# A change to a kernel

A Trainium2 kernel in Tile. Each change is traced through the code before it is run; then its result is given, and at the end why.

## The inputs

From the reference program:

~~~python
D_MODEL = 1024
BATCH = 1
SEQ = 256
DEPTH = 1
DEC_BATCH = 8
DEC_SEQ = 4
PAST_LEN = 1024
PAGE_SIZE = 128
D_PLE = 256
A_GROUPS = 4
A_WIDTH = 128
A_CHUNK = 128
A_DIM = A_GROUPS * A_WIDTH
B_HEADS = 8
B_HEAD_DIM = 64
B_DIM = B_HEADS * B_HEAD_DIM
MOBA_BLOCK = 256
MOBA_TOPK = 3
Q_BLOCK = 64
D_FF = 4 * D_MODEL
IN_DIM = 2 * A_DIM + 3 * B_DIM
EPS = 1e-6
kernel_name = "hymba_gmlp_moba_decode_step"
_drawn_inputs = setup_inputs
def setup_inputs(seed: int = 0) -> dict:
    key = jax.random.key(seed)
    ks = jax.random.split(key, 24)
    n_pages = PAST_LEN // PAGE_SIZE
    n_used = DEC_BATCH * n_pages
    n_pool = n_used + (n_used + 3) // 4
    f32 = jnp.float32
    nrm = lambda k, shp, sc: jax.random.normal(k, shp, f32) * sc
    gain = lambda k, shp: 1.0 + 0.05 * jax.random.normal(k, shp, f32)
    page_table = jax.random.permutation(ks[6], n_pool)[:n_used].reshape(DEC_BATCH, n_pages).astype(jnp.int32)
    return {
        "x_prompt": nrm(ks[0], (BATCH, SEQ, D_MODEL), 1.0),
        "x_sample": nrm(ks[1], (DEC_BATCH, DEC_SEQ, D_MODEL), 1.0),
        "p_prompt": nrm(ks[2], (DEPTH, BATCH, SEQ, D_PLE), 1.0),
        "p_sample": nrm(ks[3], (DEPTH, DEC_BATCH, DEC_SEQ, D_PLE), 1.0),
        "cache_k": nrm(ks[4], (DEPTH, n_pool, PAGE_SIZE, B_HEADS, B_HEAD_DIM), 1.0),
        "cache_v": nrm(ks[5], (DEPTH, n_pool, PAGE_SIZE, B_HEADS, B_HEAD_DIM), 1.0),
        "page_table": page_table,
        "ln1": gain(ks[7], (DEPTH, D_MODEL)),
        "w_in": nrm(ks[8], (DEPTH, D_MODEL, IN_DIM), D_MODEL ** -0.5),
        "a_v_norm": gain(ks[9], (DEPTH, A_GROUPS, A_WIDTH)),
        "a_ws": nrm(ks[10], (DEPTH, A_GROUPS, A_CHUNK, A_CHUNK), A_CHUNK ** -0.5),
        "a_bs": gain(ks[11], (DEPTH, A_GROUPS, A_CHUNK)),
        "q_norm": gain(ks[12], (DEPTH, B_HEAD_DIM)),
        "k_norm": gain(ks[13], (DEPTH, B_HEAD_DIM)),
        "w_out": nrm(ks[14], (DEPTH, A_DIM + B_DIM, D_MODEL), (A_DIM + B_DIM) ** -0.5),
        "ln2": gain(ks[15], (DEPTH, D_MODEL)),
        "w_up": nrm(ks[16], (DEPTH, D_MODEL, D_FF), D_MODEL ** -0.5),
        "w_down": nrm(ks[17], (DEPTH, D_FF, D_MODEL), D_FF ** -0.5),
        "ln3": gain(ks[18], (DEPTH, D_MODEL)),
        "w_ple_gate": nrm(ks[19], (DEPTH, D_MODEL, D_MODEL), D_MODEL ** -0.5),
        "w_ple_proj": nrm(ks[20], (DEPTH, D_PLE, D_MODEL), D_PLE ** -0.5),
        "ple_norm": gain(ks[21], (DEPTH, D_MODEL)),
    }
def setup_inputs(seed=0):
    import zlib
    import numpy as np
    out = dict(_drawn_inputs(seed))
    spreads = {}
    factors = {'a_bs': 2.705, 'q_norm': 8.0, 'ln3': 8.0, 'ple_norm': 3.587}
    for name, (base, spread) in spreads.items():
        noise = np.random.default_rng([zlib.crc32(name.encode()), seed]).standard_normal(out[name].shape)
        drawn = base * np.exp(spread * noise) if base else spread * noise
        out[name] = __import__('jax').numpy.asarray(drawn.astype(out[name].dtype))
    for name, factor in factors.items():
        out[name] = (out[name] * factor).astype(out[name].dtype)
    return out
~~~

## The kernel

This version passes the check below. Lines that stand in the diff are not repeated here, as marked.

~~~python
from contextlib import ExitStack
import concourse.bass as bass
import concourse.tile as tile
from concourse import mybir
from concourse._compat import with_exitstack
F32 = mybir.dt.float32
F32R = mybir.dt.float32r
I32 = mybir.dt.int32
AF = mybir.ActivationFunctionType
OP = mybir.AluOpType
AX = mybir.AxisListType
N = 288
NP = 256
NS = 32
D = 1024
EPS = 1e-6
SCALE = 0.125
NEG = -1e30
NRAW = 4
NHI = 3
# ... lines 21 to 29 stand in the diff
                     y_o, k_o, v_o, s_o):
    nc = tc.nc
    ctx.enter_context(tc.manual_schedule())
    pe, act, dve, pool, sp = nc.tensor, nc.scalar, nc.vector, nc.gpsimd, nc.sync
    sb = ctx.enter_context(tc.tile_pool(name="sb", bufs=1))
    ps = ctx.enter_context(tc.tile_pool(name="ps", bufs=1, space=bass.MemoryType.PSUM))
    uid = [0]
    def stile(shape, tag, bufs=1, dt=F32):
        uid[0] += 1
        return sb.tile(shape, dt, name=f"{tag}_{uid[0]}", tag=tag, bufs=bufs)
    def ptile(tag, bufs):
        uid[0] += 1
        return ps.tile([128, 512], F32, name=f"{tag}_{uid[0]}", tag=tag, bufs=bufs)
    def mm_ps():
        return ptile("mm", 3)
    def misc_ps():
        return ptile("misc", 3)
    def s_ps():
        return ptile("S", 2)
    def tmp():
        return stile([128, N], "tmp", 6)
    pt_sb = stile([1, 64], "pt", dt=I32)
    vec_sb = stile([128, 38], "vec")
    cst = stile([128, 604], "const")
    aws_sb = stile([128, 4, 128], "aws")
    abd_sb = stile([NS, 4, NS], "abd")
    abs_sb = stile([128, 4, 128], "abs")
    ones = stile([128, 128], "ones")
    eps = stile([128, 1], "eps")
    pool.dma_start(pt_sb, pt)
# ... lines 60 to 65 stand in the diff
    plen = lambda k: vec_sb[:, 24 + k:25 + k]
    avn = lambda k: vec_sb[:, 32 + k:33 + k]
    qng = vec_sb[:, 36:37]
    kng = vec_sb[:, 37:38]
    ident = cst[:, 0:128]
    cmask = cst[:, 128:256]
    blk = cst[:, 256:384]
    omask = cst[:, 384:448]
    hmask = cst[:, 448:456]
    sel = cst[:, 456:472]
    iota = cst[:, 472:476]
    tri = cst[:, 476:604]
    h = stile([128, 8, N], "h")
    e = stile([128, 8, N], "e")
    T1 = stile([128, 4 * N], "T1")
# ... lines 81 to 112 stand in the diff
        pe.matmul(out, lhsT=wl, rhs=xh, start=False, stop=stop)
    def split(dh, dl, src, scale=None):
        if scale is None:
            act.activation(dh, src, AF.Copy)
            dve.tensor_tensor(dl, src, dh.bitcast(F32), OP.subtract)
# ... lines 118 to 315 stand in the diff
            pp = slice(64 * hh, 64 * hh + 64)
            p = misc_ps()
            S.append(p)
            tp = (64 * hh, 0)
            pe.matmul(p[:, 0:128], lhsT=qn[pp, j, 0:128], rhs=kn[pp, j, 0:128], start=True, stop=False,
                      tile_position=tp)
            pe.matmul(p[:, 0:128], lhsT=ident, rhs=cmask, start=False, stop=True)
# ... lines 323 to 328 stand in the diff
        for hh in range(2):
            dve.tensor_reduce(mx[:, 2 * hh:2 * hh + 1], S[hh][:, 0:128], AX.X, OP.max)
            dve.tensor_reduce(mx[:, 2 * hh + 1:2 * hh + 2], S[hh][:, 256:512], AX.X, OP.max)
        dve.tensor_scalar(mx, mx, -SCALE, None, op0=OP.mult)
        for hh in range(2):
            act.activation(P[hh][:, 0:128], S[hh][:, 0:128], AF.Exp, bias=mx[:, 2 * hh:2 * hh + 1], scale=SCALE,
# ... lines 335 to 387 stand in the diff
        c0 = 256 * (n % 2)
        for j in range(4):
            for b in range(4):
                q0 = 256 * j + 128 * g + 32 * b
# ... lines 392 to 404 stand in the diff
        b5 = stile([128, 5], "b5", 2)
        dve.tensor_reduce(s1[:, 0:1], bs, AX.X, OP.min)
        dve.scalar_tensor_tensor(w4, bs, s1[:, 0:1], iota, OP.is_le, OP.mult)
        dve.tensor_reduce(s1[:, 1:2], w4, AX.X, OP.max)
        dve.tensor_scalar(b5[:, 0:4], w4, s1[:, 1:2], NEG, op0=OP.is_equal, op1=OP.mult)
        dve.memset(b5[:, 4:5], 0.0)
        dve.tensor_tensor(bm, bm, b5, OP.add)
        dve.tensor_reduce(s1[:, 2:3], bm, AX.X, OP.max)
        dve.tensor_scalar(b5, b5, s1[:, 2:3], SCALE, op0=OP.subtract, op1=OP.mult)
        sm = stile([128, 5], "sm", 2)
        for n in range(4):
# ... lines 416 to 442 stand in the diff
                pe.matmul(st["O"][32 * b:32 * b + 32, :], lhsT=PT[0:NS, 1024 + 32 * b:1056 + 32 * b], rhs=vn_s,
                          start=True, stop=False, tile_position=(0, 32 * b))
        O = st["O"]
        for j in range(2):
            for b in range(4):
                c = 128 * (2 * n + j) + 32 * b
# ... lines 449 to 484 stand in the diff
            act.activation(st["acc"], h[:, m], AF.Square)
# ... lines 486 to 526 stand in the diff
        hid += [t[:, 2 * N * i:2 * N * i + 2 * N] for i in range(7)]
    for nm in ("T5", "T6"):
# ... lines 529 to 589 stand in the diff
    i = np.arange(128)
    c[:, 0:128] = np.eye(128)
    c[:, 128:256] = np.where(i[None, :] <= i[:, None], 0.0, NEG)
    c[:, 256:384] = (i[:, None] // 64 == i[None, :] // 64)
    b4, q = i // 32, (i % 32) // 8
    for g in range(2):
        key = np.arange(32)
        ok = (key[None, :] // 4 == (4 * g + b4)[:, None]) & (key[None, :] % 4 <= q[:, None])
        c[:, 384 + 32 * g:416 + 32 * g] = np.where(ok, 0.0, NEG)
    c[:, 448:456] = (i[:, None] % 8 == np.arange(8)[None, :])
    c[:, 456:472] = (i[:, None] // 8 == np.arange(16)[None, :])
    c[:, 472:476] = np.arange(1, 5)[None, :]
    c[:, 476:604] = (i[:, None] <= i[None, :])
    return c
def kernel(x_prompt, x_sample, p_prompt, p_sample, cache_k, cache_v, page_table,
           ln1, w_in, a_v_norm, a_ws, a_bs, q_norm, k_norm, w_out,
           ln2, w_up, w_down, ln3, w_ple_gate, w_ple_proj, ple_norm):
    import numpy as np
    import concourse.bacc as _bacc
    from concourse.bass_utils import run_bass_kernel_spmd as _run
    A = lambda a: np.asarray(a)
    x = np.concatenate([A(x_prompt).reshape(NP, D), A(x_sample).reshape(NS, D)])
    p = np.concatenate([A(p_prompt).reshape(NP, 256), A(p_sample).reshape(NS, 256)])
    feat = lambda a: a.T.reshape(-1, 128, N).transpose(1, 0, 2)
    def chunks(m, kt, nf):
        a = A(m)
        a = a.reshape(a.shape[0] // (128 * kt), kt, 128, a.shape[1] // nf, nf)
        return a.transpose(3, 0, 2, 1, 4).reshape(-1, 128, 1024)
    wi = A(w_in)[0]
    cols = [wi[:, s:s + 512] for s in (1024, 1536, 2048, 512, 0)]
    wo = A(w_out)[0]
    wall = np.concatenate(
        [chunks(A(w_ple_proj)[0], 2, 512)] + [chunks(c, 8, 128) for c in cols]
        + [chunks(wo[:512], 4, 256), chunks(wo[512:], 4, 256), chunks(A(w_up)[0], 8, 128),
           chunks(A(w_down)[0], 8, 128), chunks(A(w_ple_gate)[0], 8, 128)])
    kc = A(cache_k)[0].reshape(NPOOL, 128, 4, 2, 64).transpose(0, 3, 4, 2, 1).reshape(NPOOL, 128, 512)
    vc = A(cache_v)[0].reshape(NPOOL, 128, 512)
    c8 = lambda a: A(a).reshape(-1, 128).T
    vec = np.concatenate([c8(ln1), c8(ln2), c8(ln3), c8(ple_norm), A(a_v_norm)[0].T,
                          np.tile(A(q_norm)[0], 2)[:, None], np.tile(A(k_norm)[0], 2)[:, None]], axis=1)
    ws = A(a_ws)[0]
    aws = ws.transpose(2, 0, 1)
    abd = np.zeros((8, 4, 4, 8, 4), np.float32)
    for b in range(8):
        abd[b, :, :, b, :] = ws[:, :4, :4].transpose(2, 0, 1)
    ins = {
        "w": wall, "xT": feat(x), "pT": feat(p), "kT": kc, "vP": vc,
        "pt": A(page_table).reshape(1, 64), "vec": vec, "const": _constants(),
        "aws": aws, "abd": abd.reshape(NS, 4, NS), "abs": A(a_bs)[0],
    }
    ins = {k: np.ascontiguousarray(v) for k, v in ins.items()}
    outs = {"y_o": (128, 8, N), "k_o": (128, 4, N), "v_o": (128, 4, N), "s_o": (128, 4, NS)}
    nc = _bacc.Bacc("TRN2", target_bir_lowering=False, num_devices=1)
    args = [nc.dram_tensor(k, v.shape, mybir.dt.from_np(v.dtype), kind="ExternalInput").ap() for k, v in ins.items()]
    args += [nc.dram_tensor(k, s, F32, kind="ExternalOutput").ap() for k, s in outs.items()]
    with tile.TileContext(nc) as tc:
        tile_decode_step(tc, *args)
    r = _run(nc, [ins], core_ids=[0]).results[0]
    tok = lambda a: np.ascontiguousarray(np.asarray(a).transpose(2, 1, 0).reshape(a.shape[2], -1))
    y, k, v, s = (tok(r[n]) for n in outs)
    return (y[:NP].reshape(1, NP, D), y[NP:].reshape(8, 4, D),
            k[:NP].reshape(1, 1, NP, 8, 64), v[:NP].reshape(1, 1, NP, 8, 64),
            k[NP:].reshape(1, 8, 4, 8, 64), v[NP:].reshape(1, 8, 4, 8, 64),
            s.reshape(1, 8, 4, 4, 128))
~~~

## The check

Each version is built for the chip and then run in the instruction-level simulator with its race detector on. The run must end, and the outputs must be finite and agree with the reference within bounds. A version can fail by a data race, a semaphore race, a deadlock, NaN or inf, wrong values, a read of memory that it has not written, or a refusal by the build. The simulator fills memory that was never written with NaN and refuses most reads of bytes that still belong to an earlier tile. Tile gives a tile its slot at its first write; tiles of one tag take their slots in the order in which the code first writes them, while other ready work may be reordered; a deadlock over slots is found when the kernel is built. The race detector takes semaphore waits and drains, with what follows from them, as order. Queue order serves between TensorE's matmuls and transposes, except in the row-tile case below; on another engine it does not order a compute instruction's write after an earlier compute instruction's read, whatever the distance. It also counts as data races, when nothing orders them, two engines on one PSUM bank and 32-partition quadrant, reads included; two matmuls from different row tiles of one tiling mode into one bank and quadrant; and two Pool instructions in which different Q7 cores both read or both write the same 16 partitions, the cores being counted from each operand's start partition. A wait on an engine's compute instruction covers its earlier compute instructions. Most reads of SBUF or PSUM bytes last written under another tensor's name are refused, padding included.

## Change 1, to the kernel above

~~~diff
--- before.py
+++ after.py
@@ -21,9 +21,10 @@
 NKV = 4
 N_IN = 20
 NPOOL = 80
+POOL_PAGES = (1, 4, 7)
 ORDER = (
-    "w w w w w w w w w K w w w K w w w K w w w K w w V w w V G G V G G V "
-    "K A K A K A K A V V V o o V o o O O O O"
+    "p p q l q q l m q k l k K k k v K v v v K a a a K a u u V u u V G G V G G V "
+    "A K A K A K A K o o V V V V o o O O O O"
 ).split()
 @with_exitstack
 def tile_decode_step(ctx: ExitStack, tc: tile.TileContext, w, xT, pT, kT, vP, pt, vec, const, aws, abd, abs_,
@@ -60,6 +61,8 @@
     pool.dma_start(vec_sb, vec)
     dve.memset(ones, 1.0)
     dve.memset(eps, EPS)
+    heps = stile([128, 1], "heps")
+    dve.memset(heps, -0.5 * EPS)
     ln1 = lambda k: vec_sb[:, k:k + 1]
     ln2 = lambda k: vec_sb[:, 8 + k:9 + k]
     ln3 = lambda k: vec_sb[:, 16 + k:17 + k]
@@ -81,32 +84,79 @@
     Qbd = stile([128, 4 * N], "T6")
     pool.memset(Qbd, 0.0)
     Qb = Qbd[:, :1024].rearrange("p (j b q h) -> p j b q h", j=4, b=8, q=4, h=8)
+    NW = w.shape[0]
     raw, hi, lo = {}, {}, {}
-    def load_w(c):
-        if c >= w.shape[0]:
+    def load_w(c, parts=1):
+        if c >= NW:
             return
         raw[c] = stile([128, 1024], "raw", NRAW)
-        sp.dma_start(raw[c], w[c])
-    def split_w(c):
-        if c >= w.shape[0] or c in hi:
+        n = 1024 // parts
+        for i in range(parts):
+            sp.dma_start(raw[c][:, n * i:n * i + n], w[c][:, n * i:n * i + n])
+    def split_hi(c, a=0, b=1024):
+        if c >= NW:
             return
-        hi[c] = stile([128, 1024], "hi", NHI, F32R)
-        act.activation(hi[c], raw[c], AF.Copy)
-        lo[c] = stile([128, 1024], "lo", NHI, F32R)
-        dve.tensor_tensor(lo[c], raw[c], hi[c].bitcast(F32), OP.subtract)
+        if a == 0:
+            hi[c] = stile([128, 1024], "hi", NHI, F32R)
+        act.activation(hi[c][:, a:b], raw[c][:, a:b], AF.Copy)
+    def split_lo(c, a=0, b=1024):
+        if c >= NW:
+            return
+        if a == 0:
+            lo[c] = stile([128, 1024], "lo", NHI, F32R)
+        dve.tensor_tensor(lo[c][:, a:b], raw[c][:, a:b], hi[c][:, a:b].bitcast(F32), OP.subtract)
     kvt = {}
     def load_kv(t):
         if t >= 16:
             return
         kvt[t] = stile([128, 4096], "kv", NKV)
-        kind, g, n = (t // 4) % 2, t // 8, t % 4
+        g, kind, n = t // 8, (t // 4) % 2, t % 4
         for i in range(8):
             b4, j = i // 2, i % 2
-            eng = pool if i in (1, 4, 7) else sp
+            eng = pool if i in POOL_PAGES else sp
             idx = (4 * g + b4) * 8 + 2 * n + j
             page = eng.value_load(pt_sb[0:1, idx:idx + 1], min_val=0, max_val=NPOOL - 1)
             src = (vP if kind else kT)[bass.ds(page, 1)].rearrange("o p f -> p (o f)")
             eng.dma_start(kvt[t][:, 512 * i:512 * (i + 1)], src)
+    pending = []
+    def advance(entry):
+        r = next(entry[1], None)
+        if r is not None:
+            pending.append([r, entry[1]])
+    def start(gen):
+        advance([0, gen])
+    def due(first):
+        if first:
+            for q in pending:
+                q[0] -= 1
+        while True:
+            q = next((q for q in pending if (q[0] == 0)), None)
+            if q is None:
+                return
+            pending.remove(q)
+            r = next(q[1], None)
+            if r is not None:
+                pending.append([r if r else -0.5, q[1]])
+    def step(unit=None, weights=None):
+        if weights is not None:
+            split_hi(weights + 2)
+        for q in pending:
+            q[0] = 0 if q[0] == -0.5 else q[0]
+        due(True)
+        if unit is not None:
+            r = next(unit, None)
+            if r is not None:
+                pending.append([r, unit])
+        if weights is not None:
+            split_lo(weights + 2)
+            load_w(weights + 2 + NRAW)
+        for q in pending:
+            if q[0] == -0.5:
+                q[0] = 0
+        due(False)
+    def drain():
+        while pending:
+            step()
     def mm3(out, wh, wl, xh, xl, start, stop):
         pe.matmul(out, lhsT=wh, rhs=xh, start=start, stop=False)
         pe.matmul(out, lhsT=wh, rhs=xl, start=False, stop=False)
@@ -118,198 +168,200 @@
         else:
             act.activation(dh, src, AF.Copy, scale=scale)
             dve.scalar_tensor_tensor(dl, src, scale, dh.bitcast(F32), OP.mult, OP.subtract)
-    def rstd_of(ssum, scale, rows=N):
-        s = tmp()
-        act.activation(s, ssum, AF.Sqrt, bias=eps, scale=scale)
-        return s
     def stat(src, lhsT):
         p = misc_ps()
         pe.matmul(p[:, :N], lhsT=lhsT, rhs=src, start=True, stop=True)
         return p[:, :N]
-    def rstd_full(acc):
-        p = stat(acc, ones)
-        s = rstd_of(p, 1.0 / D)
-        r = stile([128, N], "rs", 2)
-        dve.reciprocal(r, s)
-        return r
-    pend = []
-    def later(n, fn):
-        pend.append([n, fn])
-    def pump():
-        for q in pend:
-            q[0] -= 1
-        while True:
-            ready = [q for q in pend if q[0] <= 0]
-            if not ready:
-                break
-            q = ready[0]
-            pend.remove(q)
-            q[1]()
+    def rsqrt_act(ss, count):
+        y, v, y2 = tmp(), tmp(), tmp()
+        act.activation(y, ss, AF.Abs_reciprocal_sqrt, bias=eps, scale=1.0 / count)
+        act.activation(v, ss, AF.Identity, bias=heps, scale=-0.5 / count)
+        act.activation(y2, y, AF.Square)
+        return y, v, y2
+    def rsqrt_dve(r, y, v, y2):
+        dve.tensor_tensor(v, v, y2, OP.mult)
+        dve.scalar_tensor_tensor(r, v, 1.5, y, OP.add, OP.mult)
+    def g_rstd(name, acc):
+        t = rsqrt_act(stat(acc, ones), D)
+        yield 0
+        st[name] = stile([128, N], "rs", 2)
+        rsqrt_dve(st[name], *t)
+    st = {}
+    def k8(c, A, B, p=None):
+        p = mm_ps() if p is None else p
+        for k in range(8):
+            s = slice(128 * k, 128 * k + 128)
+            mm3(p[:, :N], hi[c][:, s], lo[c][:, s], A[:, k], B[:, k], k == 0, k == 7)
+        return p[:, :N]
     p_sb = stile([128, 2, N], "T5")
     sp.dma_start(p_sb, pT)
-    load_w(0)
+    load_w(0, 2)
+    load_w(1)
     sp.dma_start(h[:, 0:4], xT[:, 0:4])
+    load_w(2)
     sp.dma_start(h[:, 4:8], xT[:, 4:8])
-    for c in range(1, NRAW):
-        load_w(c)
+    load_w(3)
     pool.dma_start(cst, const)
-    pool.dma_start(aws_sb, aws)
-    pool.dma_start(abd_sb, abd)
-    pool.dma_start(abs_sb, abs_.partition_broadcast(128))
-    for t in range(NKV):
-        load_kv(t)
+    load_kv(0)
     ph = T1[:, :2 * N].bitcast(F32R).rearrange("p (k n) -> p k n", k=2)
     pl = T1[:, 2 * N:].bitcast(F32R).rearrange("p (k n) -> p k n", k=2)
     split(ph, pl, p_sb)
-    split_w(0)
-    load_w(NRAW)
-    split_w(1)
-    load_w(NRAW + 1)
+    for i in range(2):
+        split_hi(0, 512 * i, 512 * i + 512)
+        split_lo(0, 512 * i, 512 * i + 512)
+    load_w(4)
+    split_hi(1)
+    split_lo(1)
+    load_w(5)
     Ah = stile([128, 8, N], "Ah", dt=F32R)
     Al = stile([128, 8, N], "Al", dt=F32R)
     sqx = [stile([128, 4, N], "T2"), stile([128, 4, N], "T3")]
-    for k in range(8):
-        split(Ah[:, k], Al[:, k], h[:, k], ln1(k))
     xacc = [tmp(), tmp()]
-    for i in range(2):
+    def x_split(i):
+        for k in range(4 * i, 4 * i + 4):
+            split(Ah[:, k], Al[:, k], h[:, k], ln1(k))
+    def x_stat(i):
         act.activation(sqx[i], h[:, 4 * i:4 * i + 4], AF.Square)
         dve.tensor_reduce(xacc[i], sqx[i].rearrange("p k n -> p n k"), AX.X, OP.add)
-    dve.tensor_tensor(xacc[0], xacc[0], xacc[1], OP.add)
-    st = {}
-    def mask_aws():
-        dve.tensor_tensor(aws_sb, aws_sb, tri[:, None, :].to_broadcast([128, 4, 128]), OP.mult)
-        dve.tensor_tensor(abd_sb, abd_sb, tri[0:NS, None, 0:NS].to_broadcast([NS, 4, NS]), OP.mult)
-    wn = [0]
-    def k8(c, A, B):
-        p = mm_ps()
-        H, L = hi[c], lo[c]
-        for k in range(8):
-            s = slice(128 * k, 128 * k + 128)
-            mm3(p[:, :N], H[:, s], L[:, s], A[:, k], B[:, k], k == 0, k == 7)
-        return p[:, :N]
-    eacc = stile([128, N], "acc", 1)
-    def u_ple(c):
-        H, L = hi[c], lo[c]
+    x_split(0)
+    def u_p(c):
         for j in range(4):
             m = 4 * c + j
             p = mm_ps()
             for k in range(2):
                 s = slice(512 * k + 128 * j, 512 * k + 128 * j + 128)
-                mm3(p[:, :N], H[:, s], L[:, s], ph[:, k], pl[:, k], k == 0, k == 1)
+                mm3(p[:, :N], hi[c][:, s], lo[c][:, s], ph[:, k], pl[:, k], k == 0, k == 1)
             act.activation(e[:, m], p[:, :N], AF.Copy)
-            if m == 0:
-                dve.tensor_tensor(eacc, e[:, m], e[:, m], OP.mult)
-            else:
-                q = tmp()
-                act.activation(q, p[:, :N], AF.Square)
-                dve.tensor_tensor(eacc, eacc, q, OP.add)
+        x_split(1) if c == 0 else None
+        yield 1
+        x_stat(c)
         if c == 1:
-            def fin():
-                r = rstd_full(eacc)
-                def fin2():
-                    for m in range(8):
-                        dve.scalar_tensor_tensor(e[:, m], e[:, m], plen(m), r, OP.mult, OP.mult)
-                later(6, fin2)
-            later(7, fin)
-            later(1, lambda: st.__setitem__("r1", rstd_full(xacc[0])))
-    def norm_later(dst, sq, lhsT, scale, g, n=1, then=None):
-        def f():
-            p = stat(sq, lhsT)
-            s = rstd_of(p, scale)
-            r = tmp()
-            dve.reciprocal(r, s)
-            dve.scalar_tensor_tensor(dst, dst, g, r, OP.mult, OP.mult)
-            if then:
-                then()
-        later(n, f)
-    def new(name, tag):
-        st[name] = stile([128, 4, N], tag)
-        return st[name]
-    def q_done():
-        qn = st["q"]
-        for j in range(4):
+            dve.tensor_tensor(xacc[0], xacc[0], xacc[1], OP.add)
+            yield 1
+            t = rsqrt_act(stat(xacc[0], ones), D)
+            yield 0
+            st["r1"] = stile([128, N], "rs", 2)
+            rsqrt_dve(st["r1"], *t)
+    def g_embed():
+        acc = stile([128, N], "eacc")
+        act.activation(acc, e[:, 0], AF.Square)
+        for m in range(1, 8):
+            yield 1
+            q = tmp()
+            act.activation(q, e[:, m], AF.Square)
+            dve.tensor_tensor(acc, acc, q, OP.add)
+        yield 1
+        t = rsqrt_act(stat(acc, ones), D)
+        yield 0
+        r = stile([128, N], "rs", 2)
+        rsqrt_dve(r, *t)
+        for m in range(8):
+            yield 1
+            dve.scalar_tensor_tensor(e[:, m], e[:, m], plen(m), r, OP.mult, OP.mult)
+    def in_tile(c, name, tag):
+        j = (c - 2) % 4
+        if j == 0:
+            st[name] = stile([128, 4, N], tag)
+        return j, st[name][:, j]
+    def u_qk(c, name, tag, g):
+        p = k8(c, Ah, Al, s_ps() if c in (2, 3) else None)
+        yield 2 if c == 2 else 1
+        j, dst = in_tile(c, name, tag)
+        dve.tensor_tensor(dst, p, st["r1"], OP.mult)
+        sq = tmp()
+        act.activation(sq, dst, AF.Square)
+        yield 1
+        t = rsqrt_act(stat(sq, blk), 64)
+        yield 0
+        r = tmp()
+        rsqrt_dve(r, *t)
+        dve.scalar_tensor_tensor(dst, dst, g, r, OP.mult, OP.mult)
+        if name == "q":
             for hh in range(2):
                 pp = slice(64 * hh, 64 * hh + 64)
-                src = qn[pp, j, NP:N].rearrange("p (b q) -> p b q", b=8)
-                (dve if hh else pool).tensor_copy(Qb[pp, j, :, :, 2 * j + hh], src)
-    def k_done():
-        act.dma_start(k_o, st["k"])
+                src = dst[pp, NP:N].rearrange("p (b q) -> p b q", b=8)
+                if hh:
+                    act.activation(Qb[pp, j, :, :, 2 * j + hh], src, AF.Copy)
+                else:
+                    dve.tensor_copy(Qb[pp, j, :, :, 2 * j + hh], src)
+        elif j == 3:
+            yield 2
+            act.dma_start(k_o, st["k"])
     def nat(src, dst_p, dst_s):
         p = misc_ps()
         for c in range(2):
             pe.transpose(p[:, 128 * c:128 * c + 128], src[:, 128 * c:128 * c + 128], ident)
         pe.transpose(p[0:NS, 256:384], src[:, NP:N], ident)
         act.activation(dst_p, p[:, 0:256].rearrange("p (c f) -> p c f", c=2), AF.Copy)
-        dve.tensor_copy(dst_s, p[0:NS, 256:384])
+        act.activation(dst_s, p[0:NS, 256:384], AF.Copy)
     vn_p = stile([128, 2, 512], "vnp")
     vn_s = stile([NS, 512], "vns")
-    def u_in(c):
-        i = c - 2
-        grp, j = i // 4, i % 4
+    def u_v(c):
         p = k8(c, Ah, Al)
-        name = "qkvau"[grp]
-        if j == 0:
-            new(name, ["T2", "T3", "T4", "T5", "T1"][grp])
-        dst = st[name][:, j]
-        def evac():
-            dve.tensor_tensor(dst, p, st["r1"], OP.mult)
-            if grp < 2:
-                q = tmp()
-                act.activation(q, dst, AF.Square)
-                then = None
-                if j == 3:
-                    then = q_done if grp == 0 else k_done
-                norm_later(dst, q, blk, 1.0 / 64, qng if grp == 0 else kng, 1, then)
-            elif grp == 2:
-                f = slice(128 * j, 128 * j + 128)
-                later(1, lambda: nat(dst, vn_p[:, :, f], vn_s[:, f]))
-                if j == 3:
-                    act.dma_start(v_o, st["v"])
-            else:
-                act.activation(dst, dst, AF.Gelu_apprx_tanh)
-                if grp == 3:
-                    st[f"sq{j}"] = q = stile([128, 384], "PP" if j < 2 else "PPT", 2)[:, :N]
-                    act.activation(q, dst, AF.Square)
-                    if j == 3:
-                        def all_va():
-                            for jj in range(4):
-                                p2 = stat(st[f"sq{jj}"], ones)
-                                s = rstd_of(p2, 1.0 / 128)
-                                r = tmp()
-                                dve.reciprocal(r, s)
-                                d = st["a"][:, jj]
-                                dve.scalar_tensor_tensor(d, d, avn(jj), r, OP.mult, OP.mult)
-                            def fin():
-                                act.dma_start(s_o, st["a"][:, :, NP:N])
-                                for jj in range(4):
-                                    t = stile([128, 384], "PP" if jj < 2 else "PPT", 2)
-                                    st[f"an{jj}"] = t
-                                    nat(st["a"][:, jj], t[:, :256].rearrange("p (c f) -> p c f", c=2), t[0:NS, 256:384])
-                            later(2, fin)
-                        later(1, all_va)
-        if c == 2:
-            later(1, evac)
-        else:
-            evac()
+        yield 1
+        j, dst = in_tile(c, "v", "T4")
+        dve.tensor_tensor(dst, p, st["r1"], OP.mult)
+        yield 1
+        f = slice(128 * j, 128 * j + 128)
+        nat(dst, vn_p[:, :, f], vn_s[:, f])
+        if j == 3:
+            act.dma_start(v_o, st["v"])
+    def u_a(c):
+        p = k8(c, Ah, Al)
+        yield 1
+        j, dst = in_tile(c, "a", "T5")
+        dve.tensor_tensor(dst, p, st["r1"], OP.mult)
+        act.activation(dst, dst, AF.Gelu_apprx_tanh)
+        sq = stile([128, 384], "PP" if j < 2 else "PPT", 2)[:, :N]
+        act.activation(sq, dst, AF.Square)
+        st[f"sq{j}"] = sq
+        if j < 3:
+            return
+        for j in range(4):
+            if j % 2 == 0:
+                yield 1
+            t = rsqrt_act(stat(st[f"sq{j}"], ones), 128)
+            r = tmp()
+            rsqrt_dve(r, *t)
+            dst = st["a"][:, j]
+            dve.scalar_tensor_tensor(dst, dst, avn(j), r, OP.mult, OP.mult)
+        for j in range(4):
+            if j % 2 == 0:
+                yield 1
+            t = stile([128, 384], "PP" if j < 2 else "PPT", 2)
+            st[f"an{j}"] = t
+            nat(st["a"][:, j], t[:, :256].rearrange("p (c f) -> p c f", c=2), t[0:NS, 256:384])
+        yield 1
+        act.dma_start(s_o, st["a"][:, :, NP:N])
+    def u_u(c):
+        p = k8(c, Ah, Al)
+        yield 1
+        j, dst = in_tile(c, "u", "T1")
+        dve.tensor_tensor(dst, p, st["r1"], OP.mult)
+        act.activation(dst, dst, AF.Gelu_apprx_tanh)
     def mix():
         if "m" not in st:
             st["m"] = (stile([128, 8, N], "Ah", dt=F32R), stile([128, 8, N], "Al", dt=F32R))
         return st["m"]
     def u_g(g):
-        Mh, Ml = mix()
         an = st[f"an{g}"]
         p = misc_ps()
         for c in range(2):
-            pe.matmul(p[:, 128 * c:128 * c + 128], lhsT=an[:, 128 * c:128 * c + 128], rhs=aws_sb[:, g, :], start=True, stop=True)
+            pe.matmul(p[:, 128 * c:128 * c + 128], lhsT=an[:, 128 * c:128 * c + 128], rhs=aws_sb[:, g, :],
+                      start=True, stop=True)
         pe.matmul(p[:, NP:N], lhsT=an[0:NS, 256:384], rhs=abd_sb[:, g, :], start=True, stop=True)
+        yield 1
+        Mh, Ml = mix()
         t = tmp()
         dve.tensor_tensor(t[:, :NP].rearrange("p (c t) -> p c t", c=2), p[:, :NP].rearrange("p (c t) -> p c t", c=2),
                           abs_sb[:, g:g + 1, :].to_broadcast([128, 2, 128]), OP.add)
         dve.tensor_tensor(t[:, NP:].rearrange("p (b t) -> p b t", b=8), p[:, NP:N].rearrange("p (b t) -> p b t", b=8),
                           abs_sb[:, g:g + 1, 0:4].to_broadcast([128, 8, 4]), OP.add)
         dve.tensor_tensor(t, t, st["u"][:, g], OP.mult)
-        split(Mh[:, g], Ml[:, g], t)
-    def u_a(j):
+        act.activation(Mh[:, g], t, AF.Copy)
+        yield 0
+        dve.tensor_tensor(Ml[:, g], t, Mh[:, g].bitcast(F32), OP.subtract)
+    def u_A(j):
         qn, kn = st["q"], st["k"]
         S = []
         for hh in range(2):
@@ -323,6 +375,7 @@
             pe.matmul(p[:, 256:512], lhsT=qn[pp, j, 128:256], rhs=kn[pp, j, 0:256], start=True, stop=False,
                       tile_position=tp)
             pe.matmul(p[:, 384:512], lhsT=ident, rhs=cmask, start=False, stop=True)
+        yield 1
         mx = stile([128, 4], "pmx", 2)
         sm = stile([128, 4], "psm", 2)
         P = [stile([128, 384], "PP", 2) for _ in range(2)]
@@ -335,53 +388,37 @@
                            accum_out=sm[:, 2 * hh:2 * hh + 1])
             act.activation(P[hh][:, 128:384], S[hh][:, 256:512], AF.Exp, bias=mx[:, 2 * hh + 1:2 * hh + 2],
                            scale=SCALE, accum_out=sm[:, 2 * hh + 1:2 * hh + 2])
+        yield 0
         dve.reciprocal(sm, sm)
         for hh in range(2):
             dve.tensor_scalar(P[hh][:, 0:128], P[hh][:, 0:128], sm[:, 2 * hh:2 * hh + 1], None, op0=OP.mult)
             dve.tensor_scalar(P[hh][:, 128:384], P[hh][:, 128:384], sm[:, 2 * hh + 1:2 * hh + 2], None, op0=OP.mult)
-        def stage2():
-            PT = []
-            for hh in range(2):
-                p = misc_ps()
-                pe.transpose(p[:, 0:128], P[hh][:, 0:128], ident)
-                pe.transpose(p[:, 128:256], P[hh][:, 128:256], ident)
-                pe.transpose(p[:, 256:384], P[hh][:, 256:384], ident)
-                t = stile([128, 384], "PPT", 2)
-                act.activation(t, p[:, 0:384], AF.Copy)
-                PT.append(t)
-            def stage3():
-                Mh, Ml = mix()
-                p = misc_ps()
-                for hh in range(2):
-                    f = slice(128 * j + 64 * hh, 128 * j + 64 * hh + 64)
-                    pp = slice(64 * hh, 64 * hh + 64)
-                    pe.matmul(p[pp, 0:256], lhsT=vn_p[:, 0, f], rhs=PT[hh][:, 0:256], start=True, stop=False,
-                              tile_position=(0, 64 * hh))
-                    pe.matmul(p[pp, 128:256], lhsT=vn_p[:, 1, f], rhs=PT[hh][:, 256:384], start=False, stop=True,
-                              tile_position=(0, 64 * hh))
-                split(Mh[:, 4 + j, :NP], Ml[:, 4 + j, :NP], p[:, 0:256])
-            later(1, stage3)
-        later(1, stage2)
-    kvn = [0]
-    def u_kv():
-        t = kvn[0]
-        kvn[0] += 1
-        kind, g, n = (t // 4) % 2, t // 8, t % 4
-        (u_k if kind == 0 else u_v)(g, n, kvt[t])
-        load_kv(t + NKV)
-    def u_k(g, n, kt):
-        kt = kt.rearrange("p (b j c s) -> p b j c s", b=4, j=2, c=4)
-        if n == 0:
-            st["bs"] = stile([128, 4], "bs", 2)
-            st["bm"] = stile([128, 5], "bm", 2)
-            st["ow"] = stile([128, NS], "ow", 2)
-        if n == 3:
+        yield 1
+        PT = []
+        for hh in range(2):
             p = misc_ps()
-            for j in range(4):
-                pe.matmul(p[:, 0:NS], lhsT=Qbd[:, 256 * j + 128 * g:256 * j + 128 * g + 128], rhs=st["k"][:, j, NP:N],
-                          start=j == 0, stop=j == 3)
-            dve.tensor_tensor(st["ow"], p[:, 0:NS], omask[:, 32 * g:32 * g + 32], OP.add)
-            dve.tensor_reduce(st["bm"][:, 4:5], st["ow"], AX.X, OP.max)
+            for c in range(3):
+                pe.transpose(p[:, 128 * c:128 * c + 128], P[hh][:, 128 * c:128 * c + 128], ident)
+            PT.append(stile([128, 384], "PPT", 2))
+            if hh:
+                dve.tensor_copy(PT[hh], p[:, 0:384])
+            else:
+                act.activation(PT[hh], p[:, 0:384], AF.Copy)
+        yield 1
+        Mh, Ml = mix()
+        p = misc_ps()
+        for hh in range(2):
+            f = slice(128 * j + 64 * hh, 128 * j + 64 * hh + 64)
+            pp = slice(64 * hh, 64 * hh + 64)
+            pe.matmul(p[pp, 0:256], lhsT=vn_p[:, 0, f], rhs=PT[hh][:, 0:256], start=True, stop=False,
+                      tile_position=(0, 64 * hh))
+            pe.matmul(p[pp, 128:256], lhsT=vn_p[:, 1, f], rhs=PT[hh][:, 256:384], start=False, stop=True,
+                      tile_position=(0, 64 * hh))
+        yield 1
+        split(Mh[:, 4 + j, :NP], Ml[:, 4 + j, :NP], p[:, 0:256])
+    def u_K(t):
+        g, n = t // 8, t % 4
+        kt = kvt[t].rearrange("p (b j c s) -> p b j c s", b=4, j=2, c=4)
         if n % 2 == 0:
             st[f"S{n // 2}"] = s_ps()
         S = st[f"S{n // 2}"]
@@ -392,13 +429,25 @@
                 pe.matmul(S[32 * b:32 * b + 32, c0:c0 + 256].rearrange("p (j s) -> p j s", j=2),
                           lhsT=Qbd[:, q0:q0 + 32], rhs=kt[:, b, :, j, :],
                           start=j == 0, stop=j == 3, tile_position=(0, 32 * b))
-        dve.tensor_reduce(st["bs"][:, n:n + 1], S[:, c0:c0 + 256], AX.X, OP.add)
-        dve.tensor_reduce(st["bm"][:, n:n + 1], S[:, c0:c0 + 256], AX.X, OP.max)
         if n == 3:
-            softmax(g)
-    def softmax(g):
+            po = misc_ps()
+            for j in range(4):
+                pe.matmul(po[:, 0:NS], lhsT=Qbd[:, 256 * j + 128 * g:256 * j + 128 * g + 128],
+                          rhs=st["k"][:, j, NP:N], start=j == 0, stop=j == 3)
+        load_kv(t + NKV)
+        yield 1
+        if n == 0:
+            st["bs"] = stile([128, 4], "bs", 2)
+            st["bm"] = stile([128, 5], "bm", 2)
+            st["ow"] = stile([128, NS], "ow", 2)
         bs, bm, ow = st["bs"], st["bm"], st["ow"]
+        dve.tensor_reduce(bs[:, n:n + 1], S[:, c0:c0 + 256], AX.X, OP.add)
+        dve.tensor_reduce(bm[:, n:n + 1], S[:, c0:c0 + 256], AX.X, OP.max)
+        if n < 3:
+            return
         S0, S1 = st["S0"], st["S1"]
+        dve.tensor_tensor(ow, po[:, 0:NS], omask[:, 32 * g:32 * g + 32], OP.add)
+        dve.tensor_reduce(bm[:, 4:5], ow, AX.X, OP.max)
         P = stile([128, 4 * N], "T4")
         s1 = stile([128, 8], "s1", 2)
         w4 = stile([128, 4], "w4", 2)
@@ -416,27 +465,28 @@
             act.activation(P[:, 256 * n:256 * n + 256], (S0, S1)[n // 2][:, 256 * (n % 2):256 * (n % 2) + 256],
                            AF.Exp, bias=b5[:, n:n + 1], scale=SCALE, accum_out=sm[:, n:n + 1])
         act.activation(P[:, 1024:1056], ow, AF.Exp, bias=b5[:, 4:5], scale=SCALE, accum_out=sm[:, 4:5])
+        yield 0
         rs = stile([128, 1], "rsum", 2)
         dve.tensor_reduce(rs, sm, AX.X, OP.add)
         dve.reciprocal(rs, rs)
         st[f"rs{g}"] = rs
-        def trans():
-            PT = stile([128, 4 * N], "PT")
-            for i in range(2):
-                p = misc_ps()
-                for c in range(4):
-                    pe.transpose(p[:, 128 * c:128 * c + 128], P[:, 512 * i + 128 * c:512 * i + 128 * c + 128], ident)
-                if i:
-                    dve.tensor_copy(PT[:, 512 * i:512 * i + 512], p)
-                else:
-                    act.activation(PT[:, 512 * i:512 * i + 512], p, AF.Copy)
+        yield 1
+        PT = stile([128, 4 * N], "PT")
+        for i in range(2):
             p = misc_ps()
-            pe.transpose(p[0:NS, 0:128], P[:, 1024:1056], ident)
-            dve.tensor_copy(PT[0:NS, 1024:1152], p[0:NS, 0:128])
-            st[f"PT{g}"] = PT
-        later(1, trans)
-    def u_v(g, n, vt):
-        PT = st[f"PT{g}"]
+            for c in range(4):
+                pe.transpose(p[:, 128 * c:128 * c + 128], P[:, 512 * i + 128 * c:512 * i + 128 * c + 128], ident)
+            if i:
+                dve.tensor_copy(PT[:, 512 * i:512 * i + 512], p)
+            else:
+                act.activation(PT[:, 512 * i:512 * i + 512], p, AF.Copy)
+        p = misc_ps()
+        pe.transpose(p[0:NS, 0:128], P[:, 1024:1056], ident)
+        dve.tensor_copy(PT[0:NS, 1024:1152], p[0:NS, 0:128])
+        st[f"PT{g}"] = PT
+    def u_V(t):
+        g, n = t // 8, t % 4
+        PT, vt = st[f"PT{g}"], kvt[t]
         if n == 0:
             st["O"] = s_ps()
             for b in range(4):
@@ -449,36 +499,41 @@
                 v0 = 512 * (2 * b + j)
                 pe.matmul(O[32 * b:32 * b + 32, :], lhsT=PT[:, c:c + 32], rhs=vt[:, v0:v0 + 512],
                           start=False, stop=n == 3 and j == 1, tile_position=(0, 32 * b))
-        if n == 3:
-            Om = stile([128, 512], "Om")
-            dve.scalar_tensor_tensor(Om.rearrange("p (h d) -> p h d", h=8), O.rearrange("p (h d) -> p h d", h=8),
-                                     st[f"rs{g}"], hmask[:, :, None].to_broadcast([128, 8, 64]), OP.mult, OP.mult)
-            def fin():
-                Mh, Ml = mix()
-                p = misc_ps()
-                for j in range(4):
-                    pe.matmul(p[:, 16 * j:16 * j + 16], lhsT=Om[:, 128 * j:128 * j + 128], rhs=sel,
-                              start=True, stop=True)
-                t = slice(NP + 16 * g, NP + 16 * g + 16)
-                split(Mh[:, 4:8, t], Ml[:, 4:8, t], p[:, 0:64].rearrange("p (j t) -> p j t", j=4))
-            later(1, fin)
+        load_kv(t + NKV)
+        if n < 3:
+            return
+        yield 1
+        Om = stile([128, 512], "Om")
+        dve.scalar_tensor_tensor(Om.rearrange("p (h d) -> p h d", h=8), O.rearrange("p (h d) -> p h d", h=8),
+                                 st[f"rs{g}"], hmask[:, :, None].to_broadcast([128, 8, 64]), OP.mult, OP.mult)
+        yield 1
+        Mh, Ml = mix()
+        p = misc_ps()
+        for j in range(4):
+            pe.matmul(p[:, 16 * j:16 * j + 16], lhsT=Om[:, 128 * j:128 * j + 128], rhs=sel, start=True, stop=True)
+        yield 1
+        tk = slice(NP + 16 * g, NP + 16 * g + 16)
+        split(Mh[:, 4:8, tk], Ml[:, 4:8, tk], p[:, 0:64].rearrange("p (j t) -> p j t", j=4))
     def u_out(c, half):
         Mh, Ml = mix()
-        H, L = hi[c], lo[c]
         i = (c - 22) % 4
+        P = []
+        for jj in range(2):
+            p = mm_ps()
+            P.append(p)
+            for k in range(4):
+                s = slice(256 * k + 128 * jj, 256 * k + 128 * jj + 128)
+                mm3(p[:, :N], hi[c][:, s], lo[c][:, s], Mh[:, 4 * half + k], Ml[:, 4 * half + k], k == 0, k == 3)
+        yield 1
         for jj in range(2):
             m = 2 * i + jj
-            p = mm_ps()
-            for k in range(4):
-                s = slice(256 * k + 128 * jj, 256 * k + 128 * jj + 128)
-                mm3(p[:, :N], H[:, s], L[:, s], Mh[:, 4 * half + k], Ml[:, 4 * half + k], k == 0, k == 3)
-            dve.tensor_tensor(h[:, m], h[:, m], p[:, :N], OP.add)
+            dve.tensor_tensor(h[:, m], h[:, m], P[jj][:, :N], OP.add)
             if half:
-                if m % 2 == 0:
-                    st[f"L{m // 2}"] = stile([128, 4 * N], f"T{m // 2 + 1}")
-                t = st[f"L{m // 2}"].bitcast(F32R).rearrange("p (k s n) -> p k s n", k=2, s=2)
-                residual(m, t[:, m % 2, 0], t[:, m % 2, 1], ln2(m))
-    def residual(m, dh, dl, g):
+                if jj == 0:
+                    st[f"L{i}"] = stile([128, 4 * N], f"T{i + 1}")
+                t = st[f"L{i}"].bitcast(F32R).rearrange("p (k s n) -> p k s n", k=2, s=2)
+                residual(m, t[:, jj, 0], t[:, jj, 1], ln2(m), pool if 0 < m < 7 else dve)
+    def residual(m, dh, dl, g, eng):
         split(dh, dl, h[:, m], g)
         if m == 0:
             st["acc"] = stile([128, N], "acc", 1)
@@ -486,41 +541,36 @@
         else:
             q = tmp()
             act.activation(q, h[:, m], AF.Square)
-            dve.tensor_tensor(st["acc"], st["acc"], q, OP.add)
-    def step_w(fn):
-        c = wn[0]
-        wn[0] += 1
-        split_w(c + 1)
-        split_w(c + 2)
-        load_w(c + 2 + NRAW)
-        fn(c)
-        pump()
-    gi, ai = 0, 0
+            eng.tensor_tensor(st["acc"], st["acc"], q, OP.add)
+    def mask_aws():
+        pool.dma_start(aws_sb, aws)
+        pool.dma_start(abd_sb, abd)
+        pool.dma_start(abs_sb, abs_.partition_broadcast(128))
+        pool.affine_select(out=aws_sb, in_=aws_sb, pattern=[[0, 4], [1, 128]], compare_op=OP.is_ge, fill=0.0, base=0,
+                           channel_multiplier=-1)
+        pool.affine_select(out=abd_sb, in_=abd_sb, pattern=[[0, 4], [1, NS]], compare_op=OP.is_ge, fill=0.0, base=0,
+                           channel_multiplier=-1)
+    wn, kn, cnt = 0, 0, {"g": 0, "A": 0}
+    units = {
+        "p": u_p, "q": lambda c: u_qk(c, "q", "T2", qng), "k": lambda c: u_qk(c, "k", "T3", kng), "v": u_v, "a": u_a,
+        "u": u_u, "o": lambda c: u_out(c, 0), "O": lambda c: u_out(c, 1),
+    }
     for op in ORDER:
-        if op == "w":
-            c = wn[0]
-            step_w(u_ple if c < 2 else u_in)
-            if c == 8:
-                mask_aws()
+        if op in units:
+            step(units[op](wn), wn)
+            wn += 1
         elif op in "KV":
-            u_kv()
-            pump()
-        elif op == "G":
-            while pend and gi == 0:
-                pump()
-            u_g(gi)
-            gi += 1
-            pump()
-        elif op == "A":
-            u_a(ai)
-            ai += 1
-            pump()
-        elif op == "o":
-            step_w(lambda c: u_out(c, 0))
-        elif op == "O":
-            while pend and wn[0] == 26:
-                pump()
-            step_w(lambda c: u_out(c, 1))
+            step((u_K if op == "K" else u_V)(kn))
+            kn += 1
+        elif op in "GA":
+            step((u_g if op == "G" else u_A)(cnt.setdefault(op, 0)))
+            cnt[op] += 1
+        elif op == "-":
+            step()
+        elif op == "m":
+            mask_aws()
+        elif op == "l":
+            load_kv(len(kvt))
     hid = []
     for s in range(4):
         t = stile([128, 4096], "kv", NKV)
@@ -529,61 +579,67 @@
         t = stile([128, 4 * N], nm)
         hid += [t[:, 2 * N * i:2 * N * i + 2 * N] for i in range(2)]
     hid = [t.bitcast(F32R).rearrange("p (s n) -> p s n", s=2) for t in hid]
-    class Lk:
+    class Parts:
         def __init__(self, s):
             self.s = s
         def __getitem__(self, ix):
             k = ix[1]
             return st[f"L{k // 2}"].bitcast(F32R).rearrange("p (k s n) -> p k s n", k=2, s=2)[:, k % 2, self.s]
-    Lh, Ll = Lk(0), Lk(1)
-    def up_evac(m, p):
+    def u_up(c, m):
+        if m == 1:
+            yield from ()
+        p = k8(c, Parts(0), Parts(1))
+        yield 2 if m == 0 else 1
         t, r = tmp(), tmp()
         dve.tensor_tensor(t, p, st["r2"], OP.mult)
         dve.scalar_tensor_tensor(r, t, 0.0, t, OP.max, OP.mult)
-        split(hid[m][:, 0], hid[m][:, 1], r)
-    for m in range(32):
-        def up(c):
-            p = k8(c, Lh, Ll)
-            if m == 0:
-                later(1, lambda: st.__setitem__("r2", rstd_full(st["acc"])))
-                later(1, lambda: up_evac(m, p))
-            else:
-                up_evac(m, p)
-        if m == 1:
-            pump()
-        step_w(up)
-    while pend:
-        pump()
-    Gh = stile([128, 8, N], "Ah", dt=F32R)
-    Gl = stile([128, 8, N], "Al", dt=F32R)
-    for m in range(8):
-        p = mm_ps()
-        for kg in range(4):
-            def dn(c):
-                H, L = hi[c], lo[c]
-                for k in range(8):
-                    s = slice(128 * k, 128 * k + 128)
-                    x = hid[8 * kg + k]
-                    mm3(p[:, :N], H[:, s], L[:, s], x[:, 0], x[:, 1], kg == 0 and k == 0, kg == 3 and k == 7)
-            step_w(dn)
+        act.activation(hid[m][:, 0], r, AF.Copy)
+        yield 0
+        dve.tensor_tensor(hid[m][:, 1], r, hid[m][:, 0].bitcast(F32), OP.subtract)
+    def rstd_at(n, name):
+        yield n
+        yield from g_rstd(name, st["acc"])
+    def u_dn(c, m, kg):
+        if kg == 0:
+            st["dp"] = mm_ps()
+        p = st["dp"]
+        for k in range(8):
+            s = slice(128 * k, 128 * k + 128)
+            x = hid[8 * kg + k]
+            mm3(p[:, :N], hi[c][:, s], lo[c][:, s], x[:, 0], x[:, 1], kg == 0 and k == 0, kg == 3 and k == 7)
+        if kg < 3:
+            return
+        yield 1
         dve.tensor_tensor(h[:, m], h[:, m], p[:, :N], OP.add)
-        residual(m, Gh[:, m], Gl[:, m], ln3(m))
-    def gate_evac(m, p):
+        residual(m, Gh[:, m], Gl[:, m], ln3(m), dve)
+    def u_gate(c, m):
+        p = k8(c, Gh, Gl)
+        yield 2 if m == 0 else 1
         t = tmp()
         dve.tensor_tensor(t, p, st["r3"], OP.mult)
         act.activation(t, t, AF.Sigmoid)
         dve.tensor_tensor(t, t, e[:, m], OP.mult)
         dve.tensor_tensor(h[:, m], t, h[:, m], OP.add)
         sp.dma_start(y_o[:, m], h[:, m])
+    for m in range(32):
+        if m == 1:
+            start(rstd_at(1, "r2"))
+        step(u_up(wn, m), wn)
+        wn += 1
+    Gh = stile([128, 8, N], "Ah", dt=F32R)
+    Gl = stile([128, 8, N], "Al", dt=F32R)
     for m in range(8):
-        def gt(c):
-            p = k8(c, Gh, Gl)
-            if m == 0:
-                later(1, lambda: st.__setitem__("r3", rstd_full(st["acc"])))
-                later(1, lambda: gate_evac(0, p))
-            else:
-                gate_evac(m, p)
-        step_w(gt)
+        for kg in range(4):
+            if (m, kg) == (0, 2):
+                start(g_embed())
+            step(u_dn(wn, m, kg), wn)
+            wn += 1
+    for m in range(8):
+        if m == 1:
+            start(rstd_at(1, "r3"))
+        step(u_gate(wn, m), wn)
+        wn += 1
+    drain()
 def _constants():
     import numpy as np
     c = np.zeros((128, 604), np.float32)
~~~

### Trace

1. Hunks in order.
- `ORDER` is rewritten, and `POOL_PAGES` replaces the page tuple.
- `heps` is added.
- `split_w` becomes `split_hi`/`split_lo`, `load_w` takes parts, and `step`/`due`/`pending` replace `later`/`pump`.
- `rsqrt_act`/`rsqrt_dve` replace Sqrt plus reciprocal, with three `tmp` tiles each.
- Prologue: `raw[0]` comes in halves, and the `aws` loads move to `mask_aws`, now `affine_select`.
- q, k, v, a, u, G, A, K, V, out, up, down and gate become generators. c=2,3 use tag `S`, and `eacc` is a new tag.
- Some `acc` additions go to Pool, and the norm of `e` moves into the down phase.

2. Counts. `ORDER` holds p2, q4, k4, v4, a4, u4, o4, O4, which is 30 chunks. That matches 2+20+8, so c=2..5 are q, 6..9 k, 22..25 o, 26..29 O. K and V come as K4 V4 K4 V4, matching `g, kind, n = t // 8, (t // 4) % 2, t % 4`. `load_kv(0)` and three `l` fill t=0..3; each unit then loads t+4 after its matmuls. Closed.

3. Can a generator be lost in `due`? An item at -0.5 when a step starts would be set to 0 and then decremented to -1, and never match `q[0] == 0`. That needs a `yield 0` reached inside `due(False)`. After every `yield 0` the next yield is 1, 2 or the end: `u_A` 1, `u_K` 1, `g_embed` 1, the k path 2. All three `start` calls give 1 first. None is lost.

4. Weights. Step c runs `split_hi(c+2)`, the unit, `split_lo(c+2)`, `load_w(c+6)`. `hi` holds c, c+1, c+2 in three slots; c-1 was read a step earlier. Raw c+6 takes the slot of c+2, whose last reader has just been traced. The prologue splits 0 and 1 and loads 0..5. At the tail, `c >= NW` returns. Closed.

5. Is `r1` written before use? p1 is step 1. Step 2 adds `xacc`, step 3 takes the stat, and the end of step 3 writes `r1`. q2 is issued at step 2 with 2, q3 at step 3 with 1, so both evacuate at step 4. `Ah` chunks 4..7 are written in step 0, before q2's matmuls. Closed.

6. Are six `tmp` slots enough at step 5? q2 takes y, v, y2, and so does q3; both wait for `due(False)`. Then q4, issued at step 4, runs `sq = tmp()`. That is a seventh live tile, so it must be followed per queue.
- ScalarE's square into `sq4` waits for a slot. VectorE ahead of q2's `rsqrt_dve` has q4's product and `split_lo(7)`, whose `hi[7]` ScalarE wrote at the start of the step. VectorE therefore reaches `dve.tensor_tensor(v, v, y2, OP.mult)`, which is the last reader of q2's y2, and `sq4` gets that slot.
- Next, `r` of q2 is first written by the `scalar_tensor_tensor`, with six live again. TensorE is not held: after q5's `k8` it reaches `stat(sq4)` of step 6, which frees `sq4`. Its misc bank is free, since ScalarE has read the stats of q2 and q3. `r` takes that slot, its write frees y and v, and q3 follows.
- No cycle results where slots come from a free pool and each engine's order alone is kept. A strict rotation would hand `sq4` the slot of q2's y, whose last read is the write of `r`: a cycle. This is a real residual risk.

7. Other `tmp` peaks. Step 6 has q4's three plus q5's `sq`. `u_a` uses four per group, released at once. Up 0 and 1 together hold at most four. Closed.

8. `Qbd` before K0. q5 evacuates at c6, takes its stat at c7, and writes j=3 at the end of c7; K0 is next. `st["k"]` is first read by a matmul at K3. Closed.

9. PSUM slots, 3+3+2=8 banks. A2 at step a holds two misc. At a+3, A2's PV bank joins A3's two score banks, which makes three, before A3's are read. K11's `po` comes after those reads. V7's selection bank at K8 similarly joins A0's two. Tag `S`: q2/q3 end at step 4; O of group 0 ends at A0, and t=10 needs its slot later. `u_out` holds two mm banks, freed before the next pair. Up 0 and up 1 hold two. Closed.

10. Does one bank holding two n of K lose sums? K(n+1) with `start=j == 0` clears bits of a finished group, not data, as the Trainium skill's PSUM page states. TensorE against VectorE in that bank is one tensor, so the accesses are serialized.

11. SBUF tags. T1: `ph`/`pl`, then u, then L0 at O. T2/T3: `sqx`, then q/k, then L1/L2 after A3. T4: v, whose `v_o` is issued at a14; P at a17; P again after K11; L3. T5: `p_sb`, a, `hid`; `s_o` precedes. PP/PPT: sq0..3, then `an0`..`an3` (ready two steps before G0), then A, after G3. `Ah` becomes the mix tile in G0's resume, after u21. Closed.

12. PT and V. K3, a17 (exp), u18 (PT), u19, V4. K11, o, o (PT), V12. `Mh[:, 4:8]` for tokens: V15, o, o, then O26's `due` writes it before O26's matmuls. Closed.

13. Late phases. O29 resumes in up 0's `due`, before `k8`, so L3 and `acc` are complete. `r2` is written at the end of up 1, and both 0 and 1 evacuate at up 2. `hid[31]` low ends in dn(0,0) and is read at kg=3. `g_embed` takes about 17 of the 30 remaining down steps. `rs` with two slots: r1, r2, embed, r3, each two-back dead. Closed.

14. Numerics and operands. v = -0.5(ss/count+EPS), so r = y(1.5 + v·y²), one Newton step, which repairs a modest table error. `affine_select` keeps t-s >= 0, the same as `tri`, for both tensors. The Pool additions on `acc` touch only SBUF, with equal start partitions, so each core keeps its own rows. `heps` is memset before its first use.

15. Space, since the pool is near full. Fixed vectors 8032; h, e 18432; T1..T6 27648; raw, hi, lo 40960; kv 65536; tmp, rs 9216; Ah, Al 18432; acc, eacc 2304; vn 6144; PP, PPT 6144; PT 4608; Om 2048; small tiles 832. The total is 210336, under about 208 KiB, with about 2,500 left.

16. No certain fault was found. The riskiest access is the seventh `tmp` at step 5, closed by `dve.tensor_tensor(v, v, y2, OP.mult)` and the later `stat(sq4)`. If that closing fails, the failure is a build deadlock. The forecast is a pass.

Verdict before the run: it passes the check (chance of passing: 69 in 100).

### Result

The version passed the check.

## Why change 1 passed

A near version deadlocked:

~~~text
DeadlockException: Deadlock detected!
Tile kv_238_1833 (needed by I-1853, InstDMACopy from kernel.py::120) is waiting for a slot of tag 'kv' of pool 'sb' (bufs=4); all of that tag's slots are held by kv_113_844, kv_147_1083, kv_165_1302, kv_184_1519.
Tile tmp_206_1677 (needed by I-1680, InstActivation from kernel.py::178) is waiting for a slot of tag 'tmp' of pool 'sb' (bufs=6); all of that tag's slots are held by tmp_197_1660, tmp_198_1661, tmp_201_1668, tmp_202_1669, tmp_203_1670, tmp_205_1676.
[cut]
~~~

From that version to this one:

~~~diff
--- before.py
+++ after.py
@@ -315,16 +315,23 @@
         sq = stile([128, 384], "PP" if j < 2 else "PPT", 2)[:, :N]
         act.activation(sq, dst, AF.Square)
-        yield 4 - j
-        t = rsqrt_act(stat(sq, ones), 128)
-        yield 0
-        r = tmp()
-        rsqrt_dve(r, *t)
-        dve.scalar_tensor_tensor(dst, dst, avn(j), r, OP.mult, OP.mult)
-        yield 1
-        t = stile([128, 384], "PP" if j < 2 else "PPT", 2)
-        st[f"an{j}"] = t
-        nat(dst, t[:, :256].rearrange("p (c f) -> p c f", c=2), t[0:NS, 256:384])
-        if j == 3:
-            act.dma_start(s_o, st["a"][:, :, NP:N])
+        st[f"sq{j}"] = sq
+        if j < 3:
+            return
+        for j in range(4):
+            if j % 2 == 0:
+                yield 1
+            t = rsqrt_act(stat(st[f"sq{j}"], ones), 128)
+            r = tmp()
+            rsqrt_dve(r, *t)
+            dst = st["a"][:, j]
+            dve.scalar_tensor_tensor(dst, dst, avn(j), r, OP.mult, OP.mult)
+        for j in range(4):
+            if j % 2 == 0:
+                yield 1
+            t = stile([128, 384], "PP" if j < 2 else "PPT", 2)
+            st[f"an{j}"] = t
+            nat(st["a"][:, j], t[:, :256].rearrange("p (c f) -> p c f", c=2), t[0:NS, 256:384])
+        yield 1
+        act.dma_start(s_o, st["a"][:, :, NP:N])
     def u_u(c):
         p = k8(c, Ah, Al)
~~~

The place most easily broken is the `tmp` tag with its six slots. `rsqrt_act` takes three tiles, and `rsqrt_dve` needs a further tile `r`. In `u_a` the passing version has no `yield 0` between `t = rsqrt_act(stat(st[f"sq{j}"], ones), 128)` and `rsqrt_dve(r, *t)`. Each group's `r` is thus first written before the next group's `y`, so four tiles suffice per group.

In the near version, `yield 4 - j` brought groups 0, 1 and 2 together at u18, and `yield 0` put every `r` behind all nine of their tiles. The message fits: with one bank name taken before each triple, 197 and 198 are group 0's `y` and `v`, 201 to 203 are group 1's, and 205 is group 2's `y` in the slot of the freed `y2`. The waiting 206 is group 2's `v`. VectorE likely stands at group 0's `r`, which comes later in the tag's order. The `kv` wait is likely a consequence.

The deciding rule, stated with the check, is that tiles of one tag are first written in code order; the message agrees.

Elsewhere, q2, q3 and `sq4` also reach seven tiles. There only one tile stands ahead of `r`, and `stat(sq4)` on TensorE frees it.

On a chip. No chip run of this version is shown, and a pass in the simulator leaves that open.

The trace in hindsight. The forecast was right. Step 6 carries it: it follows the seventh tile through ScalarE, VectorE and TensorE. Step 7 closes the place where the near version died, though only in the words "`u_a` uses four per group, released at once"; it does not say that a `yield 0` there would be fatal. The recount confirms 210336 bytes with about 2,500 left, three misc banks at a+3, and `an3` two steps before G0. The doubt in step 6, "A strict rotation would hand `sq4` the slot of q2's y", rested on a guess about slot choice. The pass settles it, and the message shows 205 placed while 197 and 198 were still held, so freed slots are reused out of rotation.

To carry over. When work is split into generators that resume in one step, count the tiles of each tag first written before the instruction that releases them, across all generators meeting there. Check that no releasing instruction must itself first write a later tile of a full tag, unless another instruction that does not wait for that tile can free a slot for it, as `stat(sq4)` on TensorE does here.
